# A change to a kernel

A Trainium2 kernel in Tile. Each change is traced through the code before it is run; then its result is given, and at the end why.

## The inputs

From the reference program:

~~~python
D_MODEL = 2048
BATCH = 1
SEQ = 512
DEPTH = 2
SB_HEADS = 8
SB_HEAD_DIM = 128
SB_WIDTH = SB_HEADS * SB_HEAD_DIM
POOL_WINDOWS = (2, 4, 8, 16)
POOL_GROUPS = len(POOL_WINDOWS)
POOL_WIDTH = D_MODEL - SB_WIDTH
POOL_GROUP_DIM = POOL_WIDTH // POOL_GROUPS
MIX_WIDTH = SB_WIDTH + POOL_WIDTH
EVEN_IN = 4 * SB_WIDTH + 2 * POOL_WIDTH
BLOCK_Q = 128
RWKV_HEAD_DIM = 64
RWKV_HEADS = D_MODEL // RWKV_HEAD_DIM
DECAY_LORA = 96
ICLR_LORA = 96
GN_EPS = 64e-5
L2_EPS = 1e-12
LN_EPS = 1e-5
DEEPNORM_ALPHA = (2 * DEPTH) ** 0.25
DEEPNORM_BETA = (8 * DEPTH) ** -0.25
N_EVEN = (DEPTH + 1) // 2
N_ODD = DEPTH // 2
kernel_name = "hybrid_stickbreak_pool_rwkv7"
_drawn_inputs = setup_inputs
def setup_inputs(seed: int = 0) -> dict:
    key = jax.random.key(seed)
    ks = list(jax.random.split(key, 32))
    f32 = jnp.float32
    def nrm(i, shape, scale):
        return scale * jax.random.normal(ks[i], shape, f32)
    def unif(i, shape, lo, hi):
        return jax.random.uniform(ks[i], shape, f32, lo, hi)
    D = D_MODEL
    H, N = RWKV_HEADS, RWKV_HEAD_DIM
    return {
        'x': nrm(0, (BATCH, SEQ, D), 1.0),
        'ev_w_in': nrm(1, (N_EVEN, D, EVEN_IN), D ** -0.5),
        'ev_w_pool': nrm(2, (N_EVEN, POOL_GROUPS, POOL_GROUP_DIM, POOL_GROUP_DIM), POOL_GROUP_DIM ** -0.5),
        'ev_pool_scale': 1.0 + nrm(3, (N_EVEN, POOL_WIDTH), 0.1),
        'ev_w_out': nrm(4, (N_EVEN, MIX_WIDTH, D), DEEPNORM_BETA * MIX_WIDTH ** -0.5),
        'od_mu': unif(5, (N_ODD, 6, D), 0.0, 1.0),
        'od_w_r': nrm(6, (N_ODD, D, D), D ** -0.5),
        'od_w_k': nrm(7, (N_ODD, D, D), D ** -0.5),
        'od_w_v': nrm(8, (N_ODD, D, D), D ** -0.5),
        'od_w_g': nrm(9, (N_ODD, D, D), D ** -0.5),
        'od_w0': unif(10, (N_ODD, D), -6.0, 1.0),
        'od_w1': nrm(11, (N_ODD, D, DECAY_LORA), D ** -0.5),
        'od_w2': nrm(12, (N_ODD, DECAY_LORA, D), 0.5 * DECAY_LORA ** -0.5),
        'od_a0': nrm(13, (N_ODD, D), 0.1),
        'od_a1': nrm(14, (N_ODD, D, ICLR_LORA), D ** -0.5),
        'od_a2': nrm(15, (N_ODD, ICLR_LORA, D), 0.5 * ICLR_LORA ** -0.5),
        'od_k_k': 0.85 + nrm(16, (N_ODD, D), 0.05),
        'od_k_a': 1.0 + nrm(17, (N_ODD, D), 0.05),
        'od_r_k': nrm(18, (N_ODD, H, N), 0.1),
        'od_gn_w': 1.0 + nrm(19, (N_ODD, D), 0.05),
        'od_gn_b': nrm(20, (N_ODD, D), 0.02),
        'od_w_o': nrm(21, (N_ODD, D, D), DEEPNORM_BETA * D ** -0.5),
        'ln_g': 1.0 + nrm(22, (DEPTH, D), 0.02),
        'ln_b': nrm(23, (DEPTH, D), 0.02),
    }
def setup_inputs(seed=0):
    import zlib
    import numpy as np
    out = dict(_drawn_inputs(seed))
    spreads = {}
    factors = {'ev_pool_scale': 4.506,
     'od_w1': 8.0,
     'od_w2': 8.0,
     'od_a0': 8.0,
     'od_k_k': 38.881,
     'od_k_a': 6.398,
     'od_gn_w': 7.106,
     'od_gn_b': 26.939}
    for name, (base, spread) in spreads.items():
        noise = np.random.default_rng([zlib.crc32(name.encode()), seed]).standard_normal(out[name].shape)
        drawn = base * np.exp(spread * noise) if base else spread * noise
        out[name] = __import__('jax').numpy.asarray(drawn.astype(out[name].dtype))
    for name, factor in factors.items():
        out[name] = (out[name] * factor).astype(out[name].dtype)
    return out
~~~

## The kernel

This version passes the check below. Parts that the changes do not touch are left out, as marked.

~~~python
import math
from contextlib import ExitStack
import concourse.bass as bass
import concourse.tile as tile
from concourse import mybir
from concourse.masks import make_identity
F32 = mybir.dt.float32
F32R = mybir.dt.float32r
I32 = mybir.dt.int32
AF = mybir.ActivationFunctionType
ALU = mybir.AluOpType
AX = mybir.AxisListType
PSUM = bass.MemoryType.PSUM
DRAM = bass.MemoryType.DRAM
P = 128
S = 512
D = 2048
NK = D // P
NT = S // P
# ... lines 20 to 24 left out
class Kernel:
    def __init__(self, ctx, tc, ins, out):
        self.ctx, self.tc, self.nc = ctx, tc, tc.nc
        self.i = ins
        self.out = out
    def setup(self):
        nc, tc, ctx = self.nc, self.tc, self.ctx
        self.cst = ctx.enter_context(tc.tile_pool(name="cst", bufs=1))
        self.dram = ctx.enter_context(tc.tile_pool(name="dram", bufs=1, space=DRAM))
        self.lctx = ctx.enter_context(ExitStack())
        self.open_pools()
        c = self.cst
        ident = self.ident = c.tile([P, P], F32, name="ident")
        make_identity(nc, ident)
    def open_pools(self):
# ... lines 40 to 42 left out
        self.psa = self.ps_ctx.enter_context(tc.tile_pool(name="psa", bufs=4, space=PSUM))
        self.wctx = self.ctx.enter_context(ExitStack())
        self.wp = self.wctx.enter_context(tc.tile_pool(name="wp", bufs=3))
    def run(self):
# ... lines 47 to 50 left out
        x1_ctx = self.ctx.enter_context(ExitStack())
        xp = x1_ctx.enter_context(tc.tile_pool(name="x1", bufs=1))
        x1 = [xp.tile([P, S + 1], F32, name=f"x1_{k}") for k in range(NK)]
        for k in range(NK):
            nc.gpsimd.memset(x1[k][:, 0:1], 0.0)
        self.layer0_out(mixed, xhat_d, x1)
        mix_ctx.close()
        self.layer1(x1, x1_ctx)
        self.open_pools()
        self.layer1_out(xhat_d)
    def vectors(self):
        nc, i = self.nc, self.i
        rows = [
            ("psc", i["ev_pool_scale"]), ("mu", i["od_mu"]), ("w0", i["od_w0"]), ("a0", i["od_a0"]),
            ("kk", i["od_k_k"]), ("ka", i["od_k_a"]), ("rk", i["od_r_k"]), ("gw", i["od_gn_w"]),
# ... lines 66 to 68 left out
        for n, ap in rows:
            sh = ap.shape
# ... lines 71 to 76 left out
            flat.append((n, f, f.shape[0]))
        groups, cur, used = [], [], 0
        for n, f, r in flat:
            if used + r > P:
                groups.append((cur, used))
                cur, used = [], 0
            cur.append((n, f, used, r))
            used += r
        groups.append((cur, used))
        self.vec = {}
        with self.tc.tile_pool(name="vecs", bufs=len(groups)) as vp:
            for gi, (g, used) in enumerate(groups):
# ... lines 89 to 91 left out
                pt = self.psa.tile([P, 512], F32, tag="a", name=f"vps{gi}")
                nc.tensor.transpose(pt[:, :used], t[:used, :], self.ident[:used, :used])
                v = self.cst.tile([P, used], F32, name=f"vec{gi}")
                nc.vector.tensor_copy(v, pt[:, :used])
                for n, f, at, r in g:
                    self.vec[n] = v[:, at:at + r]
    def split(self, hi, lo, src):
        self.nc.scalar.copy(hi, src)
        self.nc.vector.tensor_sub(lo, src, hi.bitcast(F32))
    def mm3(self, ps, ah, al, bh, bl, start, stop):
        mm = self.nc.tensor.matmul
        mm(ps, ah, bh, start=start, stop=False)
        mm(ps, ah, bl, start=False, stop=False)
        mm(ps, al, bh, start=False, stop=stop)
    def wunit(self, ap, a, b, pool=None, bufs=None):
        pool = pool or self.wp
        raw = self.wp.tile([P, 1024], F32, tag="wraw", name="wraw", bufs=3)[:, :a * b].rearrange("p (a b) -> p a b", a=a)
        self.nc.sync.dma_start(raw, ap)
        kw = {"bufs": bufs} if bufs else {}
        hi = pool.tile([P, 1024], F32R, tag="whi", name="whi", **kw)[:, :a * b].rearrange("p (a b) -> p a b", a=a)
        lo = pool.tile([P, 1024], F32R, tag="wlo", name="wlo", **kw)[:, :a * b].rearrange("p (a b) -> p a b", a=a)
        self.split(hi, lo, raw)
        return hi, lo
    def gemm_a(self, W, c0, xs, evac, kblocks=NK, pool=None):
        ps = [self.psg.tile([P, S], F32, tag="g", name=f"ga{n}") for n in range(2)]
        for k0 in range(0, kblocks, 4):
            hi, lo = self.wunit(W[k0 * P:(k0 + 4) * P, c0:c0 + 256].rearrange("(k p) n -> p k n", p=P), 4, 256)
            for kk in range(4):
                k = k0 + kk
                for n in range(2):
                    self.mm3(ps[n], hi[:, kk, n * P:(n + 1) * P], lo[:, kk, n * P:(n + 1) * P],
                             xs[k][:, 0, :], xs[k][:, 1, :], k == 0, k == kblocks - 1)
        for n in range(2):
            evac(n, ps[n])
    def rsqrt(self, pool, v, eps, n, name, rows=P):
        nc = self.nc
        x = pool.tile([rows, n], F32, tag="rsx", name=f"rsx{name}")
        nc.vector.tensor_scalar(x, v, eps, None, ALU.add)
        yi = pool.tile([rows, n], I32, tag="rsi", name=f"rsi{name}")
        nc.vector.tensor_scalar(yi, x.bitcast(I32), 1, None, ALU.arith_shift_right)
        nc.vector.tensor_scalar(yi, yi, -1, 0x5F3759DF, ALU.mult, ALU.add)
# ... lines 133 to 139 stand in the diff
            nc.vector.tensor_mul(y, src, t)
            src = y
        return y
    def layer0(self):
        nc, tc, i = self.nc, self.tc, self.i
        x = i["x"][0]
        W = i["ev_w_in"][0]
        xs_ctx = ExitStack()
        xp = xs_ctx.enter_context(tc.tile_pool(name="x0", bufs=1))
        xs = [xp.tile([P, 2, S], F32R, name=f"x0_{k}") for k in range(NK)]
        with tc.tile_pool(name="xload", bufs=2) as lp:
            for c in range(4):
                xc = lp.tile([P, NT, 512], F32, tag="xc", name="xc")
                nc.sync.dma_start(xc, x[:, c * 512:(c + 1) * 512].rearrange("(t p) d -> p t d", p=P))
                for kk in range(4):
                    pt = self.psa.tile([P, S], F32, tag="a", name="xT")
                    for t in range(NT):
                        nc.tensor.transpose(pt[:, t * P:(t + 1) * P], xc[:, t, kk * P:(kk + 1) * P], self.ident)
                    k = c * 4 + kk
                    self.split(xs[k][:, 0, :], xs[k][:, 1, :], pt)
# ... lines 160 to 162 left out
        op = o_ctx.enter_context(tc.tile_pool(name="o0", bufs=1))
        oh = [op.tile([P, S], F32, name=f"oh{h}") for h in range(8)]
        with ExitStack() as actx:
            self.attention(actx, W, xs, oh)
        mp = mixp_ctx.enter_context(tc.tile_pool(name="mix0", bufs=1, side="right"))
        mixed = [mp.tile([P, 2, S], F32R, name=f"mixed{k}") for k in range(NK)]
        with tc.tile_pool(name="ga", bufs=2) as gp:
            for hp in range(4):
                self.gemm_a(W, 3072 + hp * 256, xs,
                            lambda n, ps: self.gate(gp, ps, oh[2 * hp + n], mixed[2 * hp + n]))
        o_ctx.close()
        with ExitStack() as pctx:
            self.pool_and_gates(pctx, W, xs, mixed)
        xs_ctx.close()
        return mixed, mixp_ctx
    def attention(self, ctx, W, xs, oh):
        nc, tc = self.nc, self.tc
        cp = ctx.enter_context(tc.tile_pool(name="attc", bufs=1))
        ap = ctx.enter_context(tc.tile_pool(name="att", bufs=1))
        nc.scalar.preload_act_table_set("natural_log_exp_and_others")
        msk = cp.tile([P, P], F32, name="msk")
        nc.gpsimd.memset(msk, 1.0)
        nc.gpsimd.affine_select(msk, msk, [[1, P]], ALU.is_gt, 0.0, base=0, channel_multiplier=-1)
        tmp = cp.tile([P, P], F32, name="atmp")
        tri = cp.tile([P, P], F32R, name="tri")
        ones = cp.tile([P, P], F32R, name="ones")
        mbig = cp.tile([P, P], F32R, name="mbig")
        idr = cp.tile([P, P], F32R, name="idr")
        tmp2 = cp.tile([P, P], F32, name="atmp2")
# ... lines 192 to 195 left out
        nc.vector.tensor_scalar(mbig, msk, -1.0, -BIG, ALU.add, ALU.mult)
        nc.vector.tensor_copy(idr, self.ident)
        off = [0, 512, 896, 1152]
        width = [512, 384, 256, 128]
        bank = [0, 1, 2, 2]
# ... lines 201 to 203 left out
        TOT = 1280
        qscale = float(128 ** -0.5)
        for hp in range(4):
            q, k, vT = {}, {}, {}
            def ev_q(n, ps):
                t = q[n] = ap.tile([P, 2, S], F32R, tag="q", name="q", bufs=2)
                nc.scalar.activation(t[:, 0, :], ps, AF.Copy, scale=qscale)
                nc.vector.scalar_tensor_tensor(t[:, 1, :], ps, qscale, t[:, 0, :].bitcast(F32), ALU.mult, ALU.subtract)
            def ev_k(n, ps):
                t = k[n] = ap.tile([P, 2, S], F32R, tag="k", name="k", bufs=2)
                self.split(t[:, 0, :], t[:, 1, :], ps)
            def ev_v(n, ps):
                t = vT[n] = ap.tile([P, S], F32, tag="vT", name="vT", bufs=2)
                nc.scalar.copy(t, ps)
            self.gemm_a(W, hp * 256, xs, ev_q)
            self.gemm_a(W, 1024 + hp * 256, xs, ev_k)
            self.gemm_a(W, 2048 + hp * 256, xs, ev_v)
            for n in range(2):
                self.head(ap, q[n], k[n], vT[n], oh[hp * 2 + n], msk, tri, ones, mbig, idr,
                          off, width, bank, bcol, boff, bw, TOT)
    def head(self, ap, q, k, vT, o, msk, tri, ones, mbig, idr, off, width, bank, bcol, boff, bw, TOT):
        nc = self.nc
        mm = nc.tensor.matmul
        vt = self.psa.tile([P, S], F32, tag="a", name="vt")
        for s in range(4):
            nc.tensor.transpose(vt[:, s * P:(s + 1) * P], vT[:, s * P:(s + 1) * P], self.ident)
# ... lines 230 to 243 left out
        nc.scalar.activation(e, e, AF.Exp, scale=-1.0)
        nc.scalar.activation(e, e, AF.Ln, bias=1.0)
# ... lines 246 to 251 left out
        for s in range(3, -1, -1):
            zz = inc[bank[s]][:, bcol[s]:bcol[s] + width[s]]
            for s2 in range(s, 4):
                c0 = (s2 - s) * P
# ... lines 256 to 264 left out
        wh = ap.tile([P, 2, TOT], F32R, tag="sh", name="wh")
        self.split(wh[:, 0, :], wh[:, 1, :], w)
        po = self.psa.tile([P, S], F32, tag="a", name="po")
# ... lines 268 to 271 left out
        nc.scalar.activation(o, po, AF.Copy, scale=0.5)
# ... lines 273 to 275 left out
        nc.scalar.activation(th, ps, AF.Tanh, scale=0.5)
# ... lines 277 to 279 left out
    def pool_and_gates(self, ctx, W, xs, mixed):
# ... lines 281 to 287 left out
        PAD = 16
        for g in range(4):
            win = 2 << g
            pd = {}
            def ev_u(n, ps):
                a = ap.tile([P, PAD + S], F32, tag="pa", name="pa")
                b = ap.tile([P, PAD + S], F32, tag="pb", name="pb")
                cc = ap.tile([P, PAD + S], F32, tag="pc", name="pc")
                nc.gpsimd.memset(a[:, :PAD], 0.0)
                nc.scalar.copy(a[:, PAD:], ps)
                src, dst, sh = a, b, 1
                while sh < win:
                    lo = 2 * sh - 1
                    nc.vector.tensor_add(dst[:, lo:], src[:, lo:], src[:, lo - sh:PAD + S - sh])
                    src, dst = dst, (cc if dst is b else b)
# ... lines 303 to 309 left out
            wh, wl = self.wunit(self.i["ev_w_pool"][0, g].rearrange("(k p) n -> p k n", p=P), 2, 256)
# ... lines 311 to 320 left out
    def proj_ln(self, ctx, W, mixed, residual, after):
        nc, tc = self.nc, self.tc
        sp = ctx.enter_context(tc.tile_pool(name="lns", bufs=1))
        rp = ctx.enter_context(tc.tile_pool(name="wres", bufs=1))
        st = [sp.tile([P, D], F32, name=f"s{t}") for t in range(NT)]
        stats = [sp.tile([P, 8, 6], F32, name=f"st{t}") for t in range(NT)]
        def unit(c0, k0, nk, w, pool=None, bufs=None):
# ... lines 328 to 337 left out
        for c0, wd in ((0, 512), (512, 512), (1024, 512), (1536, 256)):
            nk = 1024 // wd
            ps = [self.psg.tile([P, 512], F32, tag="g", name=f"gb{t}")[:, :wd] for t in range(NT)]
            for k0 in range(0, NK, nk):
# ... lines 342 to 346 left out
                else:
                    for t in range(NT):
                        for kk in range(nk):
                            mms(ps[t], t, k0 + kk, w, kk)
                        evac(t, c0, wd, ps[t])
        ws = [unit(1792, k0, 4, 256, rp, NK // 4) for k0 in range(0, NK, 4)]
        for t in range(NT):
            ps = self.psg.tile([P, 512], F32, tag="g", name="gb")[:, :256]
            for k in range(NK):
# ... lines 356 to 360 left out
            after(t, st[t], mv[:, 0:1], rstd)
    def mm3b(self, ps, ah, al, bh, bl, start, stop):
        mm = self.nc.tensor.matmul
        mm(ps, ah, bh, start=start, stop=False)
        mm(ps, al, bh, start=False, stop=False)
        mm(ps, ah, bl, start=False, stop=stop)
    def layer0_out(self, mixed, xhat_d, x1):
        nc, tc = self.nc, self.tc
        x = self.i["x"][0]
        with ExitStack() as ctx:
            xr = ctx.enter_context(tc.tile_pool(name="xres", bufs=2))
            hp = ctx.enter_context(tc.tile_pool(name="xhat", bufs=1))
            xh = {}
            def residual(t, c0, w):
                r = xr.tile([P, 512], F32, tag="xr", name="xr")[:, :w]
                nc.sync.dma_start(r, x[t * P:(t + 1) * P, c0:c0 + w])
                return r
            def after(t, sf, mean, rstd):
                nc.vector.tensor_scalar(sf, sf, mean, rstd, ALU.subtract, ALU.mult)
                nc.sync.dma_start(xhat_d[t * P:(t + 1) * P, :], sf)
                xh[t] = sf
                for c in range(4):
                    pt = self.psa.tile([P, 512], F32, tag="a", name="x1ps")
                    for kk in range(4):
                        k = c * 4 + kk
                        nc.tensor.transpose(pt[:, kk * P:(kk + 1) * P], sf[:, k * P:(k + 1) * P], self.ident)
                    for kk in range(4):
                        k = c * 4 + kk
                        dst = x1[k][:, 1 + t * P:1 + (t + 1) * P]
                        g, b = self.vec["lg"][:, k:k + 1], self.vec["lb"][:, k:k + 1]
                        if kk % 2:
                            nc.scalar.activation(dst, pt[:, kk * P:(kk + 1) * P], AF.Identity, scale=g, bias=b)
                        else:
                            nc.vector.tensor_scalar(dst, pt[:, kk * P:(kk + 1) * P], g, b, ALU.mult, ALU.add)
            self.proj_ln(ctx, self.i["ev_w_out"][0], mixed, residual, after)
    def consts1(self, cp, tp, xp):
        nc = self.nc
        f = lambda n, w=P: tp.tile([P, w], F32, name="c1" + n)
        mk = self.mk = cp.tile([P, P], F32, name="mk")
        nc.gpsimd.memset(mk, 1.0)
        nc.gpsimd.affine_select(mk[:64, :64], mk[:64, :64], [[1, 64]], ALU.is_gt, 0.0, base=0, channel_multiplier=-1)
        nc.gpsimd.affine_select(mk[:64, 64:], mk[:64, 64:], [[1, 64]], ALU.is_ge, 0.0, base=0, channel_multiplier=-1)
        nc.vector.tensor_copy(mk[64:, :], mk[:64, :])
# ... lines 404 to 410 left out
        self.md = cp.tile([P, 64], F32, name="md")
        self.m1 = cp.tile([P, 64], F32, name="m1")
        self.m2 = cp.tile([P, 64], F32, name="m2")
        nc.vector.tensor_copy(self.md, t16)
        nc.vector.tensor_sub(self.m1, t32, t16)
        nc.vector.tensor_scalar(self.m2, t32, -1.0, 1.0, ALU.mult, ALU.add)
        self.hm = cp.tile([P, 2], F32, name="hm")
# ... lines 418 to 423 left out
        self.qm = cp.tile([P, 2], F32, name="qm")
# ... lines 425 to 427 left out
        bo = f("bo")
        nc.gpsimd.memset(bo, 0.0)
        nc.gpsimd.memset(bo[:64, :64], 1.0)
        nc.gpsimd.memset(bo[64:, 64:], 1.0)
        self.bo = cp.tile([P, P], F32R, name="bor")
        nc.vector.tensor_copy(self.bo, bo)
        sel = f("sel", 512)
        nc.gpsimd.memset(sel, 0.0)
        for half in range(2):
            v = sel[64 * half:64 * half + 64].rearrange("p (a b) -> p a b", b=32)
            nc.gpsimd.affine_select(v, v, [[-2, 16], [1, 32]], ALU.not_equal, 1.0, base=-half, channel_multiplier=0)
        self.sel = xp.tile([P, 16, 32], F32R, name="selr")
        nc.vector.tensor_copy(self.sel.rearrange("p a b -> p (a b)"), sel)
# ... lines 441 to 459 stand in the diff
        return out
    def layer1(self, x1, x1_ctx):
        nc, tc, i = self.nc, self.tc, self.i
        dr = self.dram
        r_d = dr.tile([16, P, S], F32, name="r_d")
# ... lines 465 to 490 stand in the diff
            spill(k_d, n, p, ps)
            sq = tp.tile([P, S], F32, tag="sp", name="sq", bufs=2)
            nc.scalar.activation(sq, ps, AF.Square, scale=self.vec["kk"][:, p:p + 1])
            sr = tp.tile([P, 2, S], F32R, tag="sqr", name="sqr", bufs=1)
            self.split(sr[:, 0, :], sr[:, 1, :], sq)
            for j in range(2):
                nc.tensor.matmul(ss[:32, :], self.sel[:, p, :], sr[:, j, :], start=p == 0 and j == 0, stop=p == 15 and j == 1)
        for c in range(8):
            self.gemm_a(i["od_w_k"][0], c * 256, m, lambda n, ps: ev_k(c, n, ps))
        sm = tp.tile([32, S], F32, tag="sp", name="ssm", bufs=2)
        nc.vector.tensor_scalar(sm, ss[:32, :], 1e-30, None, ALU.max)
        rn = self.rsqrt(tp, sm, 0.0, S, "kk", rows=32)
        nc.vector.tensor_scalar(rn, rn, 1.0 / L2_EPS, None, ALU.min)
# ... lines 504 to 510 stand in the diff
                for kk in range(8):
                    k = k0 + kk
                    self.mm3(ps, wh[:, kk, :], wl[:, kk, :], m[k][:, 0, :], m[k][:, 1, :], k == 0, k == NK - 1)
            h = hid[nm] = hp.tile([96, 2, S], F32R, name="hid" + nm)
            if nm == "w":
                t = tp.tile([96, S], F32, tag="sp", name="th", bufs=2)
                nc.scalar.activation(t, ps, AF.Tanh)
# ... lines 518 to 524 stand in the diff
            nc.vector.scalar_tensor_tensor(th, th, 1.0, ps, ALU.add, ALU.mult)
# ... lines 526 to 549 stand in the diff
        nc.gpsimd.memset(uc.rearrange("p a b -> p (a b)")[:, ::17], 1.0)
        nd2 = tp.tile([P, 16, 32], F32, name="nd2")
        nc.gpsimd.memset(nd2, 0.0)
        sets = {}
        def vproj(p):
            ps = pv.tile([P, S], F32, tag="v", name="vps")
# ... lines 556 to 662 stand in the diff
            n1 = tp.tile([P, 8, 64], F32, tag="i1", name="n1")
            nc.gpsimd.tensor_mul(n1, N, bc(self.m1))
            n2 = tp.tile([P, 8, 64], F32, tag="i2", name="n2")
            nc.gpsimd.tensor_mul(n2, N, bc(self.m2))
            out = nd2[:, :, :16].rearrange("p t (b c) -> p c b t", b=2)
            v = nd.rearrange("p c (h b t) -> p h c b t", h=2, b=2)
            nc.vector.tensor_add(out, v[:, 0], v[:, 1])
            lt = tp.tile([P, 16, 32], F32, tag="i3", name="lt")
            nc.vector.transpose(lt.rearrange("p a b -> p (a b)"), nd2.rearrange("p a b -> p (a b)"))
            la = tp.tile([P, 16, 16], F32, tag="i4", name="la")
            nc.vector.tensor_add(la, lt[:, :, :16], lt[:, :, 16:])
            pr = tp.tile([P, 16, 16], F32, tag="i5", name="pr")
            for t in range(1, 16):
                q = pr[:, :t, :t]
                nc.vector.tensor_mul(q, uc[:, :t, :t], la[:, t, :t].unsqueeze(1).to_broadcast([P, t, t]))
                nc.vector.tensor_reduce(uc[:, :t, t], q, AX.X, ALU.add)
            dd = tp.tile([P, 2, 8, 64], F32, tag="dd", name="dd")
            for j in range(2):
                e = tp.tile([P, 16, 2, 16], F32, tag="i3", name="e")
                src = uc.rearrange("p s t -> p t s") if j == 0 else uc
                for h in range(2):
                    nc.scalar.activation(e[:, :, h, :], src, AF.Copy, scale=self.hm[:, h:h + 1])
                tb = tp.tile([P, 16, 32], F32, tag="i0", name="tb")
                nc.vector.transpose(tb.rearrange("p a b -> p (a b)"), e.rearrange("p a h b -> p (a h b)"))
                d = dd[:, j]
                for h in range(2):
                    nc.scalar.activation(d[:, :, 32 * h:32 * h + 32].rearrange("p c (b t) -> p c b t", b=2),
                                         tb[:, :, :16].rearrange("p t (b c) -> p c b t", b=2),
                                         AF.Copy, scale=self.qm[:, h:h + 1])
            D, DT = dd[:, 0], dd[:, 1]
            def prod(name, L, R):
                g = aux(name).rearrange("p (c n) -> p c n", c=8)
                for c in range(8):
                    for rows in (slice(0, 64), slice(64, 128)):
                        mm(g[rows, c, :], L[rows, c, :], R[rows, c, :], start=True, stop=True)
                return g
            q1 = tp.tile([P, 8, 64], F32, tag="i5", name="q1")
            nc.scalar.copy(q1, prod("q1", n1, DT))
            u3 = tp.tile([P, 8, 64], F32, tag="i1", name="u3")
            u3t = tp.tile([P, 8, 64], F32, tag="i3", name="u3t")
            nc.vector.tensor_add(u3t, DT, prod("c1t", D, q1))
            nc.vector.tensor_add(u3, D, prod("c1", q1, D))
# ... lines 705 to 746 stand in the diff
            nc.vector.tensor_reduce(sm, O, AX.X, ALU.add)
            nc.vector.tensor_scalar(sm, sm, 1.0 / 64, None, ALU.mult)
            nc.vector.tensor_sub(O, O, bc(sm))
            sq = tp.tile([P, 8, 64], F32, tag="pt", name="gsq")
            nc.scalar.activation(sq, O, AF.Square)
            nc.vector.tensor_reduce(sm, sq, AX.X, ALU.add)
            nc.vector.tensor_scalar(sm, sm, 1.0 / 64, None, ALU.mult)
            rs = self.rsqrt(tp, sm, GN_EPS, 8, "gn")
            nc.vector.tensor_mul(O, O, bc(rs))
            g = aux("ot")
            for t in range(4):
                nc.tensor.transpose(g[:, t * P:(t + 1) * P], s["O"][:, t].rearrange("p h n -> p (h n)"), self.ident)
# ... lines 759 to 775 stand in the diff
        nc, tc, i = self.nc, self.tc, self.i
        with ExitStack() as ctx:
            mp = ctx.enter_context(tc.tile_pool(name="mix1", bufs=1))
            cp = ctx.enter_context(tc.tile_pool(name="lnc", bufs=1))
            rp = ctx.enter_context(tc.tile_pool(name="res1", bufs=2))
            mixed = [mp.tile([P, 2, S], F32R, name=f"mixd{k}") for k in range(NK)]
            for k in range(NK):
                t = rp.tile([P, S], F32, tag="ml", name="ml")
                nc.sync.dma_start(t, self.m_d[k])
                self.split(mixed[k][:, 0, :], mixed[k][:, 1, :], t)
            bv = {}
            for n, ap in (("g0", i["ln_g"][0:1]), ("b0", i["ln_b"][0:1]), ("g1", i["ln_g"][1:2]), ("b1", i["ln_b"][1:2])):
                t = bv[n] = cp.tile([P, D], F32, name="ln" + n)
                nc.sync.dma_start(t, ap.to_broadcast([P, D]))
            def residual(t, c0, w):
                r = rp.tile([P, 512], F32, tag="xr", name="xr")[:, :w]
                nc.sync.dma_start(r, xhat_d[t * P:(t + 1) * P, c0:c0 + w])
                nc.gpsimd.tensor_mul(r, r, bv["g0"][:, c0:c0 + w])
                nc.gpsimd.tensor_add(r, r, bv["b0"][:, c0:c0 + w])
                return r
            def after(t, sf, mean, rstd):
                for c in range(4):
                    sl = slice(c * 512, c * 512 + 512)
                    nc.vector.scalar_tensor_tensor(sf[:, sl], sf[:, sl], mean, bv["g1"][:, sl], ALU.subtract, ALU.mult)
                    nc.vector.scalar_tensor_tensor(sf[:, sl], sf[:, sl], rstd, bv["b1"][:, sl], ALU.mult, ALU.add)
                    nc.sync.dma_start(self.out[0, t * P:(t + 1) * P, sl], sf[:, sl])
            self.proj_ln(ctx, i["od_w_o"][0], mixed, residual, after)
def build(tc, ins, out):
    with ExitStack() as ctx:
        k = Kernel(ctx, tc, ins, out)
        k.run()
_INS = ["x", "ev_w_in", "ev_w_pool", "ev_pool_scale", "ev_w_out", "od_mu", "od_w_r", "od_w_k", "od_w_v", "od_w_g",
        "od_w0", "od_w1", "od_w2", "od_a0", "od_a1", "od_a2", "od_k_k", "od_k_a", "od_r_k", "od_gn_w", "od_gn_b",
        "od_w_o", "ln_g", "ln_b"]
def kernel(**inputs):
# ... lines 811 to 815 left out
    for name in _INS:
        a = np.ascontiguousarray(inputs[name])
        arrays[f"in_{name}"] = a
        aps[name] = nc.dram_tensor(f"in_{name}", a.shape, mybir.dt.from_np(a.dtype), kind="ExternalInput").ap()
# ... lines 820 to 824 left out
~~~

## The check

Each version is built for the chip and then run in the instruction-level simulator with its race detector on. The run must end, and the outputs must be finite and agree with the reference within bounds. A version can fail by a data race, a semaphore race, a deadlock, NaN or inf, wrong values, a read of memory that it has not written, or a refusal by the build. The simulator fills memory that was never written with NaN and refuses most reads of bytes that still belong to an earlier tile. Tile gives a tile its slot at its first write; tiles of one tag take their slots in the order in which the code first writes them, while other ready work may be reordered; a deadlock over slots is found when the kernel is built.

## Change 1, to the kernel above

~~~diff
--- before.py
+++ after.py
@@ -133,7 +133,7 @@
         y = pool.tile([rows, n], F32, tag="rsy", name=f"rsy{name}")
         t = pool.tile([rows, n], F32, tag="rst", name=f"rst{name}")
         src = yi.bitcast(F32)
-        for _ in range(4):
+        for _ in range(3):
             nc.vector.tensor_mul(t, src, src)
             nc.vector.tensor_mul(t, t, x)
             nc.vector.tensor_scalar(t, t, -0.5, 1.5, ALU.mult, ALU.add)
@@ -441,19 +441,23 @@
         self.rst = cp.tile([P, 8, 64], F32, name="rst")
         nc.gpsimd.memset(self.rst, 1.0)
         nc.gpsimd.memset(self.rst[:, :, 0:1], 0.0)
+        self.omu = cp.tile([P, 96], F32, name="omu")
+        nc.vector.tensor_scalar(self.omu, self.vec["mu"], -1.0, 1.0, ALU.mult, ALU.add)
+        self.pcs = cp.tile([P, 16, 8], F32, name="pcs")
         self.hv = {}
         for n in ("w0", "a0", "kk", "ka"):
             t = self.hv[n] = cp.tile([P, 16], F32, name="h" + n)
             nc.vector.tensor_scalar(t, self.vec[n], 0.5, None, ALU.mult)
         t = self.hv["oka"] = cp.tile([P, 16], F32, name="oka")
         nc.vector.tensor_scalar(t, self.vec["ka"], -0.5, 1.0, ALU.mult, ALU.add)
-    def mixes(self, mp, tp, x1, xx, j):
+    def mixes(self, mp, tp, x1, j):
         nc = self.nc
         out = []
         for k in range(NK):
             t = tp.tile([P, S], F32, tag="mxf", name="mxf", bufs=2)
-            mu = self.vec["mu"][:, j * 16 + k:j * 16 + k + 1]
-            nc.vector.scalar_tensor_tensor(t, xx[k], mu, x1[k][:, 1:], ALU.mult, ALU.add)
+            c = slice(j * 16 + k, j * 16 + k + 1)
+            nc.scalar.activation(t, x1[k][:, 1:], AF.Copy, scale=self.omu[:, c])
+            nc.vector.scalar_tensor_tensor(t, x1[k][:, :S], self.vec["mu"][:, c], t, ALU.mult, ALU.add)
             m = mp.tile([P, 2, S], F32R, tag="mx", name="mx")
             self.split(m[:, 0, :], m[:, 1, :], t)
             out.append(m)
@@ -465,26 +469,26 @@
         k_d = dr.tile([16, P, S], F32, name="k_d")
         g_d = dr.tile([16, P, S], F32, name="g_d")
         rn_d = dr.tile([32, S], F32, name="rn_d")
+        ar_d = dr.tile([16, P, 1024], F32, name="ar_d")
+        bk_d = dr.tile([16, P, 1024], F32, name="bk_d")
+        bc_d = dr.tile([16, P, S], F32, name="bc_d")
         m_d = self.m_d = dr.tile([16, P, S], F32, name="m_d")
         cp = self.lctx.enter_context(tc.tile_pool(name="cst1", bufs=1, side="right"))
         mp = self.lctx.enter_context(tc.tile_pool(name="mx", bufs=16, side="right"))
-        hp = self.lctx.enter_context(tc.tile_pool(name="lora", bufs=1, side="right"))
+        hp = x1_ctx.enter_context(tc.tile_pool(name="lora", bufs=1))
         xp = x1_ctx.enter_context(tc.tile_pool(name="xx", bufs=1))
         with tc.tile_pool(name="c1tmp", bufs=1) as tp:
             self.consts1(cp, tp, xp)
-        xx = [xp.tile([P, S], F32, name=f"xx{k}") for k in range(NK)]
-        for k in range(NK):
-            nc.vector.tensor_sub(xx[k], x1[k][:, 0:S], x1[k][:, 1:S + 1])
         tp = x1_ctx.enter_context(tc.tile_pool(name="l1t", bufs=1))
         def spill(dst, n, c, ps):
             t = tp.tile([P, S], F32, tag="sp", name="spill", bufs=2)
             nc.scalar.copy(t, ps)
             nc.sync.dma_start(dst[c], t)
             return t
-        m = self.mixes(mp, tp, x1, xx, 0)
+        m = self.mixes(mp, tp, x1, 0)
         for c in range(8):
             self.gemm_a(i["od_w_r"][0], c * 256, m, lambda n, ps: spill(r_d, n, 2 * c + n, ps))
-        m = self.mixes(mp, tp, x1, xx, 2)
+        m = self.mixes(mp, tp, x1, 2)
         ss = self.psa.tile([P, S], F32, tag="a", name="ssq")
         def ev_k(c, n, ps):
             p = 2 * c + n
@@ -504,7 +508,7 @@
         nc.sync.dma_start(rn_d[:, :], rn)
         hid = {}
         for nm, j, w in (("w", 1, i["od_w1"][0]), ("a", 4, i["od_a1"][0])):
-            m = self.mixes(mp, tp, x1, xx, j)
+            m = self.mixes(mp, tp, x1, j)
             ps = self.psg.tile([P, S], F32, tag="g", name="lo")[:96, :]
             for k0 in (0, 8):
                 wh, wl = self.wunit(w[k0 * P:(k0 + 8) * P, :].rearrange("(k p) n -> p k n", p=P), 8, 96)
@@ -518,7 +522,7 @@
                 self.split(h[:, 0, :], h[:, 1, :], t)
             else:
                 self.split(h[:, 0, :], h[:, 1, :], ps)
-        m = self.mixes(mp, tp, x1, xx, 5)
+        m = self.mixes(mp, tp, x1, 5)
         def ev_g(c, n, ps):
             th = tp.tile([P, S], F32, tag="sp", name="gth", bufs=2)
             nc.scalar.activation(th, ps, AF.Tanh, scale=0.5)
@@ -526,24 +530,79 @@
             nc.sync.dma_start(g_d[2 * c + n], th)
         for c in range(8):
             self.gemm_a(i["od_w_g"][0], c * 256, m, lambda n, ps: ev_g(c, n, ps))
-        m = self.mixes(mp, tp, x1, xx, 3)
+            for p in (2 * c, 2 * c + 1):
+                self.prep(tp, p, hid, r_d, k_d, rn_d, ar_d, bk_d, bc_d)
+        m = self.mixes(mp, tp, x1, 3)
         x1_ctx.close()
         self.ps_ctx.close()
         self.wctx.close()
         with ExitStack() as sctx:
-            self.scan(sctx, m, hid, r_d, k_d, g_d, rn_d, m_d)
+            self.scan(sctx, m, ar_d, bk_d, bc_d, g_d, m_d)
         self.lctx.close()
-    def scan(self, ctx, xv, hid, r_d, k_d, g_d, rn_d, m_d):
+    def prep(self, tp, p, hid, r_d, k_d, rn_d, ar_d, bk_d, bc_d):
+        nc, i = self.nc, self.i
+        CE = math.exp(-0.5) / 2
+        T = lambda tag, name, shape=(P, S): tp.tile(list(shape), F32, tag=tag, name=name)
+        c8 = lambda t: t.rearrange("p (c t) -> p c t", c=8)
+        col = lambda v: v[:, p:p + 1]
+        r, k, rn = T("pr", "pr"), T("pk", "pk"), T("pn", "pn")
+        nc.sync.dma_start(r, r_d[p])
+        nc.sync.dma_start(k, k_d[p])
+        for h in range(2):
+            nc.sync.dma_start(rn[64 * h:64 * h + 64, :], rn_d[2 * p + h:2 * p + h + 1, :].to_broadcast([64, S]))
+        w2 = T("w2", "w2", (96, 2, P))
+        nc.sync.dma_start(w2[:, 0, :], i["od_w2"][0][:, p * P:(p + 1) * P])
+        nc.sync.dma_start(w2[:, 1, :], i["od_a2"][0][:, p * P:(p + 1) * P])
+        w2h = tp.tile([96, 2, 2, P], F32R, tag="w2h", name="w2h")
+        self.split(w2h[:, 0], w2h[:, 1], w2)
+        pre = []
+        for j, nm in enumerate("wa"):
+            ps = self.psa.tile([P, S], F32, tag="a", name="pre" + nm)
+            self.mm3(ps, w2h[:, 0, j, :], w2h[:, 1, j, :], hid[nm][:, 0, :], hid[nm][:, 1, :], True, True)
+            pre.append(ps)
+        tw, ta = T("ptw", "ptw"), T("pta", "pta")
+        nc.scalar.activation(tw, pre[0], AF.Tanh, bias=col(self.hv["w0"]), scale=0.5)
+        nc.scalar.activation(ta, pre[1], AF.Tanh, bias=col(self.hv["a0"]), scale=0.5)
+        nc.scalar.activation(tw, tw, AF.Copy, bias=1.0)
+        L = T("pL", "pL")
+        nc.vector.tensor_tensor_scan(L, self.rst.rearrange("p a b -> p (a b)"), tw, 0.0, ALU.mult, ALU.add)
+        Pi = T("pPi", "pPi", (P, 8, 65))
+        nc.gpsimd.memset(Pi[:, :, 0:1], 1.0)
+        nc.scalar.activation(Pi[:, :, 1:], c8(L), AF.Exp, scale=-CE)
+        iP = tw
+        nc.scalar.activation(iP, L, AF.Exp, scale=CE)
+        nc.gpsimd.tensor_copy(self.pcs[:, p, :].unsqueeze(2), Pi[:, :, 64:65])
+        AR, BK = T("pAR", "pAR", (P, 8, 2, 64)), T("pBK", "pBK", (P, 8, 2, 64))
+        nc.vector.scalar_tensor_tensor(rn, k, col(self.hv["kk"]), rn, ALU.mult, ALU.mult)
+        nc.vector.scalar_tensor_tensor(AR[:, :, 0, :], c8(rn), -2.0, Pi[:, :, 0:64], ALU.mult, ALU.mult)
+        nc.vector.tensor_mul(AR[:, :, 1, :], c8(r), Pi[:, :, 1:])
+        nc.sync.dma_start(ar_d[p], AR.rearrange("p a b c -> p (a b c)"))
+        nc.vector.scalar_tensor_tensor(rn, ta, 1.0, rn, ALU.add, ALU.mult)
+        nc.vector.tensor_mul(BK[:, :, 0, :], c8(rn), c8(iP))
+        nc.scalar.activation(ta, ta, AF.Identity, scale=col(self.hv["ka"]), bias=col(self.hv["oka"]))
+        nc.vector.tensor_mul(k, k, ta)
+        nc.vector.tensor_mul(BK[:, :, 1, :], c8(k), c8(iP))
+        nc.sync.dma_start(bk_d[p], BK.rearrange("p a b c -> p (a b c)"))
+        nc.vector.scalar_tensor_tensor(r, r, col(self.vec["rk"]), k, ALU.mult, ALU.mult)
+        rk = tp.tile([P, 2, S], F32R, tag="sqr", name="rkr")
+        self.split(rk[:, 0, :], rk[:, 1, :], r)
+        pb = self.psa.tile([P, S], F32, tag="a", name="pb")
+        for j in range(2):
+            nc.tensor.matmul(pb, self.bo, rk[:, j, :], start=j == 0, stop=j == 1)
+        bc = T("pL", "pbc")
+        nc.scalar.copy(bc, pb)
+        nc.sync.dma_start(bc_d[p], bc)
+    def scan(self, ctx, xv, ar_d, bk_d, bc_d, g_d, m_d):
         nc, tc, i = self.nc, self.tc, self.i
         mm = nc.tensor.matmul
-        CE = math.exp(-0.5) / 2
         pv = ctx.enter_context(tc.tile_pool(name="pv", bufs=2, space=PSUM))
         pa = ctx.enter_context(tc.tile_pool(name="pa", bufs=3, space=PSUM))
         pc = ctx.enter_context(tc.tile_pool(name="pc", bufs=3, space=PSUM))
         wp = ctx.enter_context(tc.tile_pool(name="swp", bufs=2))
-        st = ctx.enter_context(tc.tile_pool(name="set", bufs=2))
+        st = ctx.enter_context(tc.tile_pool(name="set", bufs=3))
         tp = ctx.enter_context(tc.tile_pool(name="stmp", bufs=1))
         Wv = i["od_w_v"][0]
+        lo, hi = slice(0, 64), slice(64, 128)
         aux = lambda n: pa.tile([P, S], F32, tag="a", name=n)
         uc = tp.tile([P, 16, 16], F32, name="uc")
         nc.gpsimd.memset(uc, 0.0)
@@ -556,107 +615,55 @@
             for k0 in (0, 8):
                 raw = wp.tile([P, 8, P], F32, tag="wraw", name="wraw")
                 nc.sync.dma_start(raw, Wv[k0 * P:(k0 + 8) * P, p * P:(p + 1) * P].rearrange("(k p) n -> p k n", p=P))
-                hi = wp.tile([P, 8, P], F32R, tag="whi", name="whi")
-                lo = wp.tile([P, 8, P], F32R, tag="wlo", name="wlo")
-                self.split(hi, lo, raw)
+                wh = wp.tile([P, 8, P], F32R, tag="whi", name="whi")
+                wl = wp.tile([P, 8, P], F32R, tag="wlo", name="wlo")
+                self.split(wh, wl, raw)
                 for kk in range(8):
                     k = k0 + kk
-                    self.mm3(ps, hi[:, kk, :], lo[:, kk, :], xv[k][:, 0, :], xv[k][:, 1, :], k == 0, k == NK - 1)
-            vT = st.tile([P, S], F32, tag="vT", name="vT")
+                    self.mm3(ps, wh[:, kk, :], wl[:, kk, :], xv[k][:, 0, :], xv[k][:, 1, :], k == 0, k == NK - 1)
+            vT = tp.tile([P, S], F32, tag="vT", name="vT", bufs=2)
             nc.scalar.copy(vT, ps)
             sets.setdefault(p, {})["vT"] = vT
-        def prep(p):
+        def gprod(p):
             s = sets.setdefault(p, {})
-            ld = {}
-            for n, src in (("r", r_d[p]), ("k", k_d[p]), ("g", g_d[p])):
-                t = ld[n] = tp.tile([P, S], F32, tag="ld" + n, name="ld" + n)
-                nc.sync.dma_start(t, src)
-            rn = tp.tile([P, S], F32, tag="ldn", name="ldn")
-            for h in range(2):
-                nc.sync.dma_start(rn[64 * h:64 * h + 64, :], rn_d[2 * p + h:2 * p + h + 1, :].to_broadcast([64, S]))
-            r, k = ld["r"], ld["k"]
-            s["g"] = ld["g"]
-            w2 = tp.tile([96, 2, P], F32, tag="w2", name="w2")
-            nc.sync.dma_start(w2[:, 0, :], i["od_w2"][0][:, p * P:(p + 1) * P])
-            nc.sync.dma_start(w2[:, 1, :], i["od_a2"][0][:, p * P:(p + 1) * P])
-            w2h = tp.tile([96, 2, 2, P], F32R, tag="w2h", name="w2h")
-            self.split(w2h[:, 0], w2h[:, 1], w2)
-            pw, pq = aux("pw"), aux("pq")
-            for j, (nm, ps) in enumerate((("w", pw), ("a", pq))):
-                self.mm3(ps, w2h[:, 0, j, :], w2h[:, 1, j, :], hid[nm][:, 0, :], hid[nm][:, 1, :], True, True)
-            col = lambda v: v[:, p:p + 1]
-            tw = tp.tile([P, S], F32, tag="i2", name="tw")
-            nc.scalar.activation(tw, pw, AF.Tanh, bias=col(self.hv["w0"]), scale=0.5)
-            ta = tp.tile([P, S], F32, tag="i1", name="ta")
-            nc.scalar.activation(ta, pq, AF.Tanh, bias=col(self.hv["a0"]), scale=0.5)
-            nc.vector.tensor_scalar(tw, tw, 1.0, None, ALU.add)
-            L = tp.tile([P, S], F32, tag="i0", name="L")
-            nc.vector.tensor_tensor_scan(L, self.rst.rearrange("p a b -> p (a b)"), tw, 0.0, ALU.mult, ALU.add)
-            Pi = s["Pi"] = st.tile([P, 8, 65], F32, tag="Pi", name="Pi")
-            nc.gpsimd.memset(Pi[:, :, 0:1], 1.0)
-            c8 = lambda t: t.rearrange("p (c t) -> p c t", c=8)
-            nc.scalar.activation(Pi[:, :, 1:], c8(L), AF.Exp, scale=-CE)
-            iP = tw
-            nc.scalar.activation(iP, L, AF.Exp, scale=CE)
-            LE = s["LE"] = st.tile([P, 8, 2, 64], F32, tag="LE", name="LE")
-            LO = s["LO"] = st.tile([P, 8, 2, 64], F32, tag="LO", name="LO")
-            BK = tp.tile([P, 8, 2, 64], F32, tag="BK", name="BK")
-            nc.vector.scalar_tensor_tensor(rn, k, col(self.hv["kk"]), rn, ALU.mult, ALU.mult)
-            nc.vector.scalar_tensor_tensor(LE[:, :, 0, :], c8(rn), -2.0, Pi[:, :, 0:64], ALU.mult, ALU.mult)
-            nc.vector.tensor_mul(LE[:, :, 1, :], c8(r), Pi[:, :, 1:])
-            nc.sync.dma_start(LO[64:], LE[64:])
-            nc.vector.scalar_tensor_tensor(rn, ta, 1.0, rn, ALU.add, ALU.mult)
-            nc.vector.tensor_mul(BK[:, :, 0, :], c8(rn), c8(iP))
-            nc.scalar.activation(ta, ta, AF.Identity, scale=col(self.hv["ka"]), bias=col(self.hv["oka"]))
-            nc.vector.tensor_mul(k, k, ta)
-            nc.vector.tensor_mul(BK[:, :, 1, :], c8(k), c8(iP))
-            nc.vector.scalar_tensor_tensor(r, r, col(self.vec["rk"]), k, ALU.mult, ALU.mult)
-            rk = tp.tile([P, 2, S], F32R, tag="dd", name="rkr")
-            self.split(rk[:, 0, :], rk[:, 1, :], r)
-            pb = aux("pb")
-            for j in range(2):
-                mm(pb, self.bo, rk[:, j, :], start=j == 0, stop=j == 1)
-            bv = s["bv"] = st.tile([P, S], F32, tag="bv", name="bv")
-            nc.vector.tensor_mul(bv, s["vT"], pb)
-            N = tp.tile([P, 8, 64], F32, tag="N", name="N")
-            AB = s["AB"] = st.tile([64, 8, 2, 64], F32, tag="AB", name="AB")
-            mk4 = lambda rows, c0, c1: self.mk[rows, c0:c1].unsqueeze(1).to_broadcast([64, 4, c1 - c0])
-            lo, hi = slice(0, 64), slice(64, 128)
-            for odd in (1, 0):
-                rows = hi if odd else lo
+            AR = s["AR"] = st.tile([P, 8, 2, 64], F32, tag="AR", name="AR")
+            nc.sync.dma_start(AR.rearrange("p a b c -> p (a b c)"), ar_d[p])
+            BK = tp.tile([P, 8, P], F32, tag="BK", name="BK", bufs=2)
+            nc.sync.dma_start(BK.rearrange("p a b -> p (a b)"), bk_d[p])
+            N = s["N"] = tp.tile([P, 8, 64], F32, tag="N", name="N", bufs=2)
+            s["Z"] = []
+            for h, rows in ((0, lo), (1, hi)):
+                Z = st.tile([P, 8, P], F32, tag=f"Z{h}", name=f"Z{h}")
                 for b in range(2):
-                    g = aux("g")
-                    g4 = g.rearrange("p (c n) -> p c n", c=4)
+                    g = aux("g").rearrange("p (c n) -> p c n", c=4)
                     for c in range(4):
-                        cc = 4 * b + c
-                        mm(g4[:, c, :], BK[rows, cc].rearrange("p a b -> p (a b)"),
-                           LE[rows, cc].rearrange("p a b -> p (a b)"), start=True, stop=True)
-                    cs = slice(4 * b, 4 * b + 4)
-                    nc.vector.tensor_mul(N[rows, cs, :], g4[lo, :, :64], mk4(lo, 0, 64))
-                    nc.vector.tensor_mul(AB[:, cs, odd, :], g4[lo, :, 64:], mk4(lo, 64, 128))
-                    dst = LO[lo, cs] if odd else LE[hi, cs]
-                    nc.vector.tensor_mul(dst.rearrange("p c a b -> p c (a b)"), g4[hi], mk4(hi, 0, 128))
+                        mm(g[:, c, :], BK[rows, 4 * b + c, :], AR[rows, 4 * b + c].rearrange("p a b -> p (a b)"),
+                           start=True, stop=True)
+                    nc.vector.tensor_mul(Z[:, 4 * b:4 * b + 4, :], g, self.mk.unsqueeze(1).to_broadcast([P, 4, P]))
+                nc.scalar.copy(N[rows], Z[lo, :, :64])
+                s["Z"].append(Z)
             BT = s["BT"] = st.tile([P, 8, P], F32, tag="BT", name="BT")
             for b in range(2):
                 g = aux("bt")
                 for c in range(4):
-                    nc.tensor.transpose(g[:, c * P:(c + 1) * P], BK[:, 4 * b + c].rearrange("p a b -> p (a b)"), self.ident)
+                    nc.tensor.transpose(g[:, c * P:(c + 1) * P], BK[:, 4 * b + c, :], self.ident)
                 nc.scalar.copy(BT[:, 4 * b:4 * b + 4, :], g.rearrange("p (c n) -> p c n", c=4))
-            s["U"] = inverse(N)
-            RX = s["RX"] = st.tile([P, 8, 2, 64], F32, tag="RX", name="RX")
+        def vprep(p):
+            s = sets[p]
+            bv = s["bv"] = tp.tile([P, S], F32, tag="bv", name="bv", bufs=2)
+            nc.sync.dma_start(bv, bc_d[p])
+            nc.vector.tensor_mul(bv, s["vT"], bv)
             RS = s["RS"] = st.tile([P, 8, 2, 64], F32, tag="RS", name="RS")
-            nc.gpsimd.memset(RX[lo, 0, 0, :], 0.0)
-            nc.gpsimd.memset(RX[hi, 0, 1, :], 0.0)
+            nc.gpsimd.memset(RS[lo], 0.0)
             g = aux("vt")
             for t in range(4):
                 nc.tensor.transpose(g[:, t * P:(t + 1) * P], s["vT"][:, t * P:(t + 1) * P], self.ident)
             g5 = g.rearrange("p (t h n) -> p t h n", t=4, h=2)
             for par, rows in ((0, lo), (1, hi)):
-                nc.scalar.copy(RX[hi, par::2, 0, :], g5[rows, :, 0, :])
-                nc.scalar.copy(RX[lo, par::2, 1, :], g5[rows, :, 1, :])
                 nc.scalar.copy(RS[hi, par::2], g5[rows])
-        def inverse(N):
-            U = st.tile([P, 8, 64], F32, tag="U", name="U")
+        def inverse(p):
+            N = sets[p]["N"]
+            U = sets[p]["U"] = st.tile([P, 8, 64], F32, tag="U", name="U")
             bc = lambda m: m.unsqueeze(1).to_broadcast([P, 8, 64])
             nd = tp.tile([P, 8, 64], F32, tag="i0", name="nd")
             nc.gpsimd.tensor_mul(nd, N, bc(self.md))
@@ -705,42 +712,52 @@
             q2 = tp.tile([P, 8, 64], F32, tag="i5", name="q2")
             nc.scalar.copy(q2, prod("q2", n2, u3t))
             nc.vector.tensor_add(U, u3, prod("c2", q2, u3))
-            return U
         def chain(p):
             s = sets[p]
-            lo, hi = slice(0, 64), slice(64, 128)
-            LE, LO, RX, RS, U, AB, BT, Pi = (s[n] for n in ("LE", "LO", "RX", "RS", "U", "AB", "BT", "Pi"))
+            AR, RS, U, BT, Z = (s[n] for n in ("AR", "RS", "U", "BT", "Z"))
+            half = (lo, hi)
             O = s["O"] = tp.tile([P, 4, 2, 64], F32, tag="O", name="O")
+            M = None
             for c in range(8):
+                pC = self.pcs[:, p, c:c + 1]
                 xa = pc.tile([P, S], F32, tag="c", name="xa")
-                mm(xa[lo, :64], LE[:, c, 0, :], RX[:, c, 0, :], start=True, stop=True)
-                mm(xa[hi, :64], LO[:, c, 0, :], RX[:, c, 1, :], start=True, stop=True)
+                for h in range(2):
+                    mm(xa[half[h], :64], Z[h][:, c, :64], RS[:, c, h, :], start=True, stop=c == 0)
+                    if c:
+                        mm(xa[half[h], :64], AR[half[h], c, 0, :], M[half[h], :], start=False, stop=True)
                 xs = tp.tile([P, 64], F32, tag="xs", name="xs", bufs=2)
                 nc.vector.tensor_copy(xs, xa[:, :64])
                 sa = pc.tile([P, S], F32, tag="c", name="sa")
-                mm(sa[lo, :64], U[lo, c, :], xs[lo, :], start=True, stop=True)
-                mm(sa[hi, :64], U[hi, c, :], xs[hi, :], start=True, stop=True)
+                for h in range(2):
+                    mm(sa[half[h], :64], U[half[h], c, :], xs[half[h], :], start=True, stop=True)
                 nc.vector.tensor_copy(RS[lo, c, 0, :], sa[lo, :64])
                 nc.scalar.copy(RS[lo, c, 1, :], sa[hi, :64])
+                Mn = None
                 if c < 7:
-                    m0 = tp.tile([P, 64], F32, tag="m0", name="m0", bufs=2)
-                    nc.gpsimd.tensor_scalar(m0[lo], RX[lo, c, 0, :], Pi[lo, c, 64:65], None, ALU.mult)
-                    nc.gpsimd.tensor_scalar(m0[hi], RX[hi, c, 1, :], Pi[hi, c, 64:65], None, ALU.mult)
                     s1 = pc.tile([P, S], F32, tag="c", name="s1")
-                    mm(s1[lo, :64], BT[:, c, 0:64], RS[:, c, 0, :], start=True, stop=True)
-                    mm(s1[hi, :64], BT[:, c, 64:128], RS[:, c, 1, :], start=True, stop=True)
-                    nc.vector.scalar_tensor_tensor(RX[lo, c + 1, 0, :], s1[lo, :64], Pi[lo, c, 64:65], m0[lo], ALU.mult, ALU.add)
-                    nc.vector.scalar_tensor_tensor(RX[hi, c + 1, 1, :], s1[hi, :64], Pi[hi, c, 64:65], m0[hi], ALU.mult, ALU.add)
+                    for h in range(2):
+                        mm(s1[half[h], :64], BT[:, c, 64 * h:64 * h + 64], RS[:, c, h, :], start=True, stop=True)
+                    Mn = tp.tile([P, 64], F32, tag="M", name="M", bufs=3)
+                    if c:
+                        m0 = tp.tile([P, 64], F32, tag="m0", name="m0", bufs=2)
+                        nc.gpsimd.tensor_scalar(m0, M, pC, None, ALU.mult)
+                        nc.vector.scalar_tensor_tensor(Mn, s1[:, :64], pC, m0, ALU.mult, ALU.add)
+                    else:
+                        nc.vector.tensor_scalar(Mn, s1[:, :64], pC, None, ALU.mult)
                 if c % 2 == 0:
-                    o = pv.tile([P, S], F32, tag="o", name="o", bufs=1) if False else pc.tile([P, S], F32, tag="c", name="o")
-                rows = hi if c % 2 else lo
-                for h, X in ((0, LE), (1, LO)):
-                    mm(o[rows, 64 * h:64 * h + 64], X[:, c, 1, :], RX[:, c, h, :], start=True, stop=False)
-                    mm(o[rows, 64 * h:64 * h + 64], AB[:, c, h, :], RS[lo, c, h, :], start=False, stop=True)
+                    o = pc.tile([P, S], F32, tag="c", name="o")
+                for h in range(2):
+                    oo = o[half[c % 2], 64 * h:64 * h + 64]
+                    if c:
+                        mm(oo, AR[half[h], c, 1, :], M[half[h], :], start=True, stop=False)
+                    mm(oo, Z[h][:, c, 64:], RS[:, c, h, :], start=c == 0, stop=True)
                 if c % 2:
                     nc.scalar.copy(O[:, c // 2], o[:, :128].rearrange("p (h n) -> p h n", h=2))
+                M = Mn
         def post(p):
             s = sets[p]
+            gt = tp.tile([P, S], F32, tag="ldg", name="ldg")
+            nc.sync.dma_start(gt, g_d[p])
             O = s["O"].rearrange("p t h n -> p (t h) n")
             sm = tp.tile([P, 8], F32, tag="gs", name="gs")
             bc = lambda t: t.unsqueeze(2).to_broadcast([P, 8, 64])
@@ -759,17 +776,22 @@
             m = tp.tile([P, S], F32, tag="pt", name="gm")
             nc.scalar.activation(m, g, AF.Identity, scale=self.vec["gw"][:, p:p + 1], bias=self.vec["gb"][:, p:p + 1])
             nc.vector.tensor_add(m, m, s["bv"])
-            nc.vector.scalar_tensor_tensor(m, m, 0.5, s["g"], ALU.mult, ALU.mult)
+            nc.vector.scalar_tensor_tensor(m, m, 0.5, gt, ALU.mult, ALU.mult)
             nc.sync.dma_start(m_d[p], m)
             del sets[p]
+        gprod(0)
+        inverse(0)
         vproj(0)
-        prep(0)
+        vprep(0)
+        gprod(1)
         vproj(1)
         for p in range(16):
             chain(p)
             if p < 15:
-                prep(p + 1)
+                inverse(p + 1)
+                vprep(p + 1)
             if p < 14:
+                gprod(p + 2)
                 vproj(p + 2)
             post(p)
     def layer1_out(self, xhat_d):
~~~

### Trace

1. Hunks in order.
- `rsqrt`: 4 Newton steps become 3; tags `rsy`, `rst`.
- `consts1`: new `omu` [128,96] and `pcs` [128,16,8] in `cst1`.
- `mixes`: `xx` dropped; one ScalarE Copy and one `scalar_tensor_tensor` on `t` (tag `mxf`).
- `layer1`: DRAM tiles `ar_d`, `bk_d`, `bc_d`; pool `lora` moves from `lctx` (right side) to `x1_ctx`; `prep` is called inside the gate loop.
- `prep`: now a method; pool `l1t`, new tags, PSUM `psa` tag `a`; writes `pcs`.
- `scan`: `set` gets bufs=3; `vT` moves to `stmp` bufs=2.
- `gprod`: loads `AR`, `BK`; builds `Z0`, `Z1`, `N`, `BT` through `pa`.
- `vprep`: `bv`, `RS`; `RX` gone.
- `inverse(p)`: reads `sets[p]["N"]`.
- `chain`: state in `M` (bufs=3); new matmul groups into `xa`, `o` in `pc`.
- `post`: loads `gt`. New call order.

2. `rsqrt`. The seed error is about 3.4e-2. Each step gives roughly 1.5e²: 1.7e-3, 4.5e-6, 3e-11. Three steps reach fp32 rounding.

3. `mixes`. Old value: x + mu·(xprev − x). New: `t` = x·(1−mu), then `x1[k][:, :S]`·mu + `t`. Equal. Index `j*16+k` peaks at 5·16+15 = 95, inside 96 columns. Column 0 of `x1` comes from the `memset` in `run`. A Copy with a pointer scale is legal, as `scale=self.hm[:, h:h + 1]` shows; `AF.Copy, bias=1.0` uses an immediate.

4. SBUF before the scan. Removed: `xx`, 16 × 2 KiB = 32 KiB. Added in `l1t`: `pr`, `pk`, `pn`, `ptw`, `pta`, `pL` 12 KiB, `w2` 1, `w2h` 2, `pPi` 2080 B, `pAR`, `pBK` 8: about 25 KiB. `rkr` reuses `sqr` (4 KiB, pool bufs=1). Net smaller. `hid` is last read in `prep`, before `x1_ctx.close()`.

5. `prep` slots and data. `psa` has 4 slots: `ssq` is released after `sm`; each call takes `prew`, `prea`, `pb`. `pbc` shares tag `pL` with `L`; both Exp reads of `L` precede `nc.scalar.copy(bc, pb)` on ScalarE, so the slot is free. `r_d`, `k_d`, `rn_d` are written earlier in `layer1`, and `ar_d[p]`, `bk_d[p]`, `bc_d[p]` here for p = 0..15 before the scan reads them; Tile tracks those DRAM tiles. `pcs[:, p, :]` takes `Pi[:, :, 64:65]`, shape [128,8,1] on both sides, SBUF only, so GpSimd may do it.

6. SBUF in the scan. `set`: AR 4, Z0 4, Z1 4, BT 4, RS 4, U 2 = 22 KiB × 3 = 66 KiB. Old: about 30 KiB × 2 = 60. `stmp` gains vT 4, bv 4, BK +4, N +2, loses `ldr`, `ldk`, `ldn`, `w2`, `w2h` (9): +5, leaving out `M` (3 × 256 B). `lora` (8 KiB) is gone. Net about +3 KiB; the total depends on lines left out and is not formed.

7. Slots over the loop. `vT` bufs=2: `vT(p+2)` needs `vT(p)`, released by `vprep(p)`, earlier in code. `bv(p+2)` is written in trip p+1, after `post(p)`. `N(p+2)` waits on `inverse(p)`. `AR` at p = 0: sets 0, 1, 2 live, 3 slots. In `chain`, `pc` has 3 slots: at c = 1, `o` stays live, `xa` takes a second, `sa` a third, `s1` reuses `xa`'s after `tensor_copy(xs, ...)`. No cycle appears.

8. `gprod` values. `Z[h]` rows are BK columns (b on 0–63, k on 64–127), columns are A then R, masked by `mk`. `N[rows]` takes the b·A block, as before; `N[hi]` from `Z[lo]` is a single-input ScalarE copy across partitions. Head 1 matmuls use row tile 64 and head 0 row tile 0, but each `aux("g")` tile holds one head only, so no `g` tile receives both row tiles.

9. `xa` at c = 0: `Z[h][:, 0, :64]` against `RS[:, 0, h, :]`, K = 128. `RS[lo]` is 0 from `nc.gpsimd.memset(RS[lo], 0.0)`, `RS[hi]` is V from `vprep`; the product is the k·A term. At c = 1 a second matmul adds A·M with K = 64: h = 0 writes partitions 0–63, h = 1 partitions 64–127. Row tiles differ but the quadrants are disjoint, and each has its own `start=True`. Values match the old `LE`/`RX` form.

10. `M`: c = 0 gives `s1`·pC, later (`s1` + M)·pC via `m0`. At c = 7 `Mn` is None and the `o` matmuls still read `M` from c = 6, since `M = Mn` comes last. `pC` spans 128 partitions, matching both heads.

11. The `o` group. `oo = o[half[c % 2], 64 * h:64 * h + 64]`: the partitions follow c, the columns follow h, while the operands `AR[half[h], c, 1, :]` and `M[half[h], :]` follow h. Do two row tiles write one bank × quadrant? c = 0: only the two K = 128 matmuls. c = 1, output partitions 64–127 of one bank:
- h = 0: row tile at 0 (K = 64), columns 0–63, `start=True`;
- h = 0: `Z[0]`, K = 128, accumulates;
- h = 1: row tile at 64 (K = 64), columns 64–127, `start=True`;
- h = 1: `Z[1]`, K = 128, accumulates.
The written-bits are sound: group 0 ends before the second `start=True` clears the bank's bits, and data stays. The row tiles are the trouble. The old code's K = 64 matmuls into `o` were `AB[:, c, h, :]` with `RS[lo, ...]`, both on row tile 0. Now row tile 0 and row tile 64 write the same bank and the same two quadrants. The Trainium skill, "PSUM — Partial Sum Buffer", states that different row tiles cannot access one bank at the same time, that software must synchronize them, and that such writes raised the collision error whatever the columns.

12. What orders them? Both are TensorE writes into one tile, and Tile gives two TensorE instructions queue order only; no line adds a wait. All four need only `M`, `RS` and `AR`, written before, so they can issue back to back. One K = 128 matmul lies between the two. The Trainium skill, "TensorE: Matmul & The Clock Gate", says matmuls start and end in program order but that different row groups run concurrently, a few ns apart. Whether a full-array matmul in between keeps the two writes apart, the Trainium skill does not say; it is no semaphore. The third matmul also follows a differently tiled write to that bank directly. The pattern repeats for c = 1..7 and every p. `prod` differs: its two row tiles go to disjoint partitions.

13. `post`. `gt` is loaded from `g_d[p]`, written by `ev_g`; one slot, released by the last multiply. The removed `LO` DMA and `RX` copies leave no reader.

14. Weighing. Values, initialisation and slots close; the scan's SBUF total is unformed with small growth. The one open fault is step 11: row tiles 0 and 64 writing one bank × quadrant of `o` with no wait, first at p = 0, c = 1. The intervening K = 128 matmul leaves some doubt, but the forecast is a PSUM bank conflict reported as a data race.

Verdict before the run: it fails with a data race (chance of passing: 40 in 100).

### Result

The version failed with a data race.

~~~text
PsumBankConflict: PSUM bank conflict (core 0): PE WRITE(o_11272) and the earlier PE WRITE(o_11272) both use PSUM bank 6, partitions 0-31, and nothing orders them: the earlier instruction is PE instruction #6787 and engine PE is only synchronized with PE instructions through #6783. PSUM collision: two Tensor Engine matmuls from different row tiles (stationary operands at SBUF partitions 0 and 64, tiling mode 64x64) write the same PSUM bank quadrant (partitions 0-63 and 0-63) without ordering. The PE array runs different row tiles of one tiling mode concurrently; on trn2 this is NRT error 1004 (PSUM_COLLISION) at 4 or more fp32 columns per matmul and silently wrong sums at 1-2 columns.
Prior Instruction I-11273 :  PE Matmult out=[dt.float32@o_11272_set:[[512, 64], [1, 64]]] in=[dt.float32@M_11244_set:[[64, 64], [1, 64]], dt.float32@AR_10828_set+320:[[1024, 64], [1, 64]]] start_tensor_calc=True stop_tensor_calc=False tile_size=(64, 64) tile_position=(0, 0)  update:S[PE_49]+=4
Current Instruction I-11275 :  PE Matmult out=[dt.float32@o_11272_set+64:[[512, 64], [1, 64]]] in=[dt.float32@M_11244_set+4096:[[64, 64], [1, 64]], dt.float32@AR_10828_set+65856:[[1024, 64], [1, 64]]] start_tensor_calc=True stop_tensor_calc=False tile_size=(64, 64) tile_position=(64, 0) 
~~~

## Trying a fix

Step 11 found this fault. Offset `AR_10828_set+320` is 2·128+64, so c = 2: I-11273 (row tile 0) and I-11275 (row tile 64) both write partitions 0-63 of `o_11272`. A repair must give each row tile its own quadrants; letting partitions follow h needs no extra bank.

~~~diff
--- before.py
+++ after.py
@@ -748,10 +748,12 @@
                     o = pc.tile([P, S], F32, tag="c", name="o")
                 for h in range(2):
-                    oo = o[half[c % 2], 64 * h:64 * h + 64]
+                    oo = o[half[h], 64 * (c % 2):64 * (c % 2) + 64]
                     if c:
                         mm(oo, AR[half[h], c, 1, :], M[half[h], :], start=True, stop=False)
                     mm(oo, Z[h][:, c, 64:], RS[:, c, h, :], start=c == 0, stop=True)
                 if c % 2:
-                    nc.scalar.copy(O[:, c // 2], o[:, :128].rearrange("p (h n) -> p h n", h=2))
+                    for h in range(2):
+                        for b in range(2):
+                            nc.scalar.copy(O[half[b], c // 2, h, :], o[half[h], 64 * b:64 * b + 64])
                 M = Mn
         def post(p):
~~~

Row tile 0 now writes only partitions 0-63 of `o` and row tile 64 only 64-127, as in `xa`. The odd chunk's `start=True` clears bits after the even sums are complete. Four ScalarE copies restore the old layout of `O`; two cross partition halves, as the copy from `sa[hi]` does. Slots in `pc` and SBUF sizes stay. The remaining risk is a later fault or wrong values that this early stop hid. Chance of passing: 85 in 100.

The patched version passed the check.

The patched version passed, so the checker finds no unordered row tiles in `o`, and the copies rebuild `O` with values in bounds; it was not run on a chip. The patch cures the fault: row tile 0 keeps to partitions 0-63 of `o`, row tile 64 to 64-127. It gives up one copy per chunk pair for four ScalarE copies. The try's "must" is too strict: a PSUM tile of its own for each row tile, or a wait between the two writes, would also meet the rule. No run tested the change's other hunks alone.

## Why change 1 failed

The rule comes from the message and from the Trainium skill, "PSUM — Partial Sum Buffer": different row tiles of one tiling mode may not write one bank quadrant unsynchronized. Before the change, the K = 64 matmuls into `o` read `AB[:, c, h, :]` and `RS[lo, c, h, :]`, both on row tile 0, and the others had K = 128. Whether a chip would be harmed at 64 columns (error 1004) with the K = 128 matmul between was not run.

The trace in hindsight. Step 11 decided it: partitions follow c, operands follow h. Step 14's "first at p = 0, c = 1" is not borne out: the reported pair is c = 2, partitions 0-63. Step 12 claims the pattern for "c = 1..7", yet c = 1 drew no report; some wait likely ordered it. Step 12 is false in "need only `M`, `RS` and `AR`": two of the four matmuls read `Z[h]`. Step 11 overstates in "whatever the columns": the message gives error 1004 at 4 or more fp32 columns per matmul and silently wrong sums at 1-2. Step 6 is false in "about 30 KiB × 2 = 60": the old `set` sums to 4+4+4+4+4+4+2+2+2+2 ≈ 32 KiB, 64 for two slots, so its own terms give 66 − 64 + 5 − 8 = −1 KiB, not "about +3". Its total rested on left-out lines; the build found space. The result settles step 12's doubt for the checker: the K = 128 matmul between is no ordering. The patched version's pass supports step 14's finding that values, initialisation and slots close.

To carry over. When a change brings matmuls of K = 64 or less whose operands lie on different row tiles (here partitions 0 and 64) into one PSUM tile, list for each the operand's start partition and the output's bank and quadrants. Two row tiles of one tiling mode on the same bank quadrant can collide even at disjoint columns unless a wait or an explicit drain orders them.
